# A change to a kernel

A Trainium2 kernel in raw Bass. Each change is traced through the code before it is run; then its result is given, and at the end why.

## The inputs

From the reference program:

~~~python
D_MODEL = 1024
BATCH = 1
SEQ = 128
DEPTH = 1
DEC_BATCH = 1
DEC_SEQ = 1024
PAST_LEN = 128
GRID_W = 64
RWKV_HEADS = 8
RWKV_HEAD_DIM = 64
RWKV_WIDTH = RWKV_HEADS * RWKV_HEAD_DIM
DECAY_LORA = 64
ICLR_LORA = 64
GATE_LORA = 128
N_DIRS = 2
FOURIER_GROUPS = 4
FOURIER_GROUP_DIM = 128
FOURIER_WIDTH = FOURIER_GROUPS * FOURIER_GROUP_DIM
N_BRANCHES = 2
D_FF = 2816
N_MOD = 9
NORM_EPS = 1e-6
GN_EPS = 64e-5
OFF_WD = 3 * RWKV_WIDTH
OFF_AD = OFF_WD + N_DIRS * DECAY_LORA
OFF_GD = OFF_AD + N_DIRS * ICLR_LORA
OFF_F = OFF_GD + GATE_LORA
OFF_GATE = OFF_F + FOURIER_WIDTH
PROJ_W = OFF_GATE + N_BRANCHES * D_MODEL
kernel_name = "hybrid_rwkv7_fnet_macaron_diffusion_step"
_drawn_inputs = setup_inputs
def setup_inputs(seed: int = 0) -> dict:
    key = jax.random.key(seed)
    ks = iter(jax.random.split(key, 40))
    nrm = lambda shape, s: jax.random.normal(next(ks), shape, jnp.float32) * s
    L, D = DEPTH, D_MODEL
    st_shape = (DEC_BATCH, DEPTH, RWKV_HEADS, RWKV_HEAD_DIM, RWKV_HEAD_DIM)
    conv = nrm((L, 3, 3 * RWKV_WIDTH), 0.2)
    conv = conv.at[:, 1].add(1.0)
    return {
        "x_prompt": nrm((BATCH, SEQ, D), 1.0),
        "x_sample": nrm((DEC_BATCH, DEC_SEQ, D), 1.0),
        "state_rwkv_fwd": nrm(st_shape, 0.5),
        "state_rwkv_bwd": nrm(st_shape, 0.5),
        "c": nrm((DEC_BATCH, D), 1.0),
        "c_ctx": nrm((D,), 1.0),
        "ada_w": nrm((L, D, N_MOD * D), 0.5 * D ** -0.5),
        "ada_b": nrm((L, N_MOD * D), 0.01),
        "norm_w": 1.0 + nrm((L, 3, D), 0.02),
        "ffn1_w13": nrm((L, D, 2 * D_FF), D ** -0.5),
        "ffn1_w2": nrm((L, D_FF, D), D_FF ** -0.5),
        "ffn2_w13": nrm((L, D, 2 * D_FF), D ** -0.5),
        "ffn2_w2": nrm((L, D_FF, D), D_FF ** -0.5),
        "w_in": nrm((L, D, PROJ_W), D ** -0.5),
        "gate_b": nrm((L, N_BRANCHES, D), 0.1),
        "conv_rkv": conv,
        "w0": nrm((L, N_DIRS, RWKV_WIDTH), 2.0) - 2.0,
        "w_up": nrm((L, N_DIRS, DECAY_LORA, RWKV_WIDTH), 0.5 * DECAY_LORA ** -0.5),
        "a0": nrm((L, N_DIRS, RWKV_WIDTH), 0.5),
        "a_up": nrm((L, N_DIRS, ICLR_LORA, RWKV_WIDTH), 0.5 * ICLR_LORA ** -0.5),
        "g_up": nrm((L, GATE_LORA, RWKV_WIDTH), GATE_LORA ** -0.5),
        "k_k": 0.85 + nrm((L, RWKV_WIDTH), 0.1),
        "k_a": 1.0 + nrm((L, RWKV_WIDTH), 0.1),
        "r_k": nrm((L, RWKV_HEADS, RWKV_HEAD_DIM), 0.1),
        "lnx_w": 1.0 + nrm((L, RWKV_WIDTH), 0.02),
        "lnx_b": nrm((L, RWKV_WIDTH), 0.02),
        "w_o_rwkv": nrm((L, RWKV_WIDTH, D), RWKV_WIDTH ** -0.5),
        "w_fourier": nrm((L, FOURIER_WIDTH, D), FOURIER_WIDTH ** -0.5),
        "w_out": nrm((L, D, D), D ** -0.5),
        "final_norm": 1.0 + nrm((D,), 0.02),
    }
def setup_inputs(seed=0):
    import zlib
    import numpy as np
    out = dict(_drawn_inputs(seed))
    spreads = {}
    factors = {'state_rwkv_fwd': 8.0,
     'state_rwkv_bwd': 8.0,
     'gate_b': 7.455,
     'lnx_w': 8.0,
     'lnx_b': 8.0,
     'final_norm': 2.932}
    for name, (base, spread) in spreads.items():
        noise = np.random.default_rng([zlib.crc32(name.encode()), seed]).standard_normal(out[name].shape)
        drawn = base * np.exp(spread * noise) if base else spread * noise
        out[name] = __import__('jax').numpy.asarray(drawn.astype(out[name].dtype))
    for name, factor in factors.items():
        out[name] = (out[name] * factor).astype(out[name].dtype)
    return out
~~~

## The kernel

This version passes the check below. Parts that the changes do not touch are left out, as marked.

~~~python
from contextlib import ExitStack, contextmanager
import numpy as np
import concourse.bass as bass
from concourse import mybir
ALU = mybir.AluOpType
ACT = mybir.ActivationFunctionType
F32 = mybir.dt.float32
F32R = mybir.dt.float32r
P = 128
D = 1024
KT = D // P
T_CTX = 128
T_LAT = 1024
T = T_CTX + T_LAT
CH = 384
NC = T // CH
F_TILES = 2816 // P
# ... lines 18 to 21 left out
FG, FD = 4, 128
# ... lines 23 to 25 left out
DEEP, LAG = 3, 2
# ... lines 27 to 42 left out
class Kit:
    def __init__(self, nc, ctx, dram):
        self.nc, self.ctx, self.dram = nc, ctx, dram
        self.banks = [ctx.enter_context(nc.psum_tensor(f"bank{b}", [P, 512], F32)) for b in range(8)]
        self.x = self.resident("x", [P, KT, T])
        self.vec = self.resident("vec", [P, PACK_W])
        self.mod = self.resident("mod", [P, 9, KT, 2])
        self.scale = self.resident("scale", [P, 3, KT, 2])
        self.gate = self.resident("gate", [P, 3, KT, 2])
        self.ones = self.resident("ones", [P, P])
        self.eps = self.resident("eps", [P, 2])
        self.passed = nc.alloc_semaphore("passed")
    def resident(self, name, shape, dt=F32):
        return self.ctx.enter_context(self.nc.sbuf_tensor(name, shape, dt))
    def sem(self, name):
        s = self.nc.alloc_semaphore(name)
        self.stage_sems.append(s)
        return s
# ... lines 61 to 69 left out
    def hold(self, eng, sem, value):
        eng.wait_ge(sem, value)
        eng.sem_inc(self.passed, 1)
# ... lines 73 to 98 left out
class Roots:
    SQ = 3
    def __init__(self, kit, ctx, tag, prev, banks, n_inv):
        self.kit, self.nc, self.prev, self.banks, self.n_inv = kit, kit.nc, prev, banks, n_inv
        buf = lambda name, shape: ctx.enter_context(kit.nc.sbuf_tensor(f"{name}_{tag}", shape, F32))
        self.sq = buf("square", [P, 2, self.SQ, CH])
        self.inv = buf("inv_rms", [P, n_inv, CH])
        self.sq_ready = [kit.sem(f"sq_ready_{o}_{tag}") for o in ("act", "pool")]
        self.stat_done, self.rms_ready, self.inv_ready = (kit.sem(f"{s}_{tag}") for s in (
            "stat_done", "rms_ready", "inv_ready"))
# ... lines 109 to 121 left out
        out, src = self.sq[:, owner, n % self.SQ], self.at(self.kit.x, k, c)
# ... lines 123 to 145 left out
class Following(Roots):
    opens = False
    def __init__(self, kit, ctx, n, h_hi, h_lo, prev, banks):
        super().__init__(kit, ctx, f"n{n}", prev, banks, 2)
        self.n, self.h_hi, self.h_lo = n, h_hi, h_lo
        buf = lambda name, shape: ctx.enter_context(kit.nc.sbuf_tensor(f"{name}_n{n}", shape, F32))
        xn, full = buf("x_normed", [P, DEEP, CH]), buf("h_full", [P, DEEP, CH])
        self.xn, self.full = ([v[:, i] for i in range(DEEP)] for v in (xn, full))
        self.scratch_width = (2 * self.SQ + 2 + 2 * DEEP) * CH
        self.xn_ready, self.hi_ready = kit.sem(f"xn_ready_n{n}"), kit.sem(f"hi_ready_n{n}")
        self.full_ready = [kit.sem(f"full_ready_{o}_n{n}") for o in ("act", "pool")]
        self.h_ready = [kit.sem(f"h_ready_{o}_n{n}") for o in ("pool", "dve")]
# ... lines 158 to 176 left out
        engine = self.nc.vector if m % 2 or m >= KT else self.nc.gpsimd
# ... lines 178 to 220 left out
    def high(self, act, m):
        c, k = divmod(m, KT)
        act.wait_ge(self.xn_ready, m + 1)
        for cond, a, b in segments(c):
            scale, shift = self.affine(c, k, cond)
# ... lines 226 to 228 left out
        if m % 2 == 0:
            self.full_free(act, m)
            for cond, a, b in segments(c):
                scale, shift = self.affine(c, k, cond)
# ... lines 233 to 284 left out
class Opening:
    opens = True
    QW = D // 4
    SUMS = {(0, 1): (0, 1), (1, 0): (2,)}
    MADE = {(0, 1): (0, 2), (1, 1): (1, 0), (1, 2): (1, 1)}
# ... lines 290 to 298 stand in the diff
        h_hi = ctx.enter_context(nc.sbuf_tensor(f"h_hi_{tag}", [P, KT, T], F32R))
        h_lo = ctx.enter_context(nc.sbuf_tensor(f"h_lo_{tag}", [P, KT, T], F32R))
        self.silu = ctx.enter_context(nc.sbuf_tensor("cond_silu", [P, KT, 2], F32))
        self.select = ctx.enter_context(nc.sbuf_tensor("select", [P, 2], F32))
        self.kit, self.n, self.h_hi, self.h_lo = kit, 0, h_hi, h_lo
        buf = lambda name, shape: scratch.enter_context(nc.sbuf_tensor(f"{name}_n0", shape, F32))
        self.sq = buf("square", [P, 3, 2, CH])
        self.inv = buf("inv_rms", [P, NC, CH])
        xn, full = buf("x_normed", [P, 2, CH]), buf("h_full", [P, 2, CH])
        past = self.sq[:].rearrange("p o b t -> p (o b t)")
        third = past[:, 0:D].rearrange("p (h x) -> p h x", h=2)
        self.rows = [rows[:, 0], rows[:, 1], third]
        self.xn = [xn[:, 0], xn[:, 1], past[:, D:D + CH]]
        self.full = [full[:, 0], full[:, 1], past[:, D + CH:D + 2 * CH]]
        self.sq_ready = [kit.sem(f"sq_ready_{o}_n0") for o in ("act", "dve", "pool")]
        (self.stat_done, self.rms_ready, self.inv_ready, self.xn_ready, self.hi_ready, self.full_ready,
         self.h_ready) = (kit.sem(f"{s}_n0") for s in (
             "stat_done", "rms_ready", "inv_ready", "xn_ready", "hi_ready", "full_ready", "h_ready"))
        self.order = [(0, k, k % 2) for k in range(KT)] + [(1, k, 2) for k in range(KT)] + [(2, k, 0) for k in range(KT)]
        names = ("vec_loaded", "select_loaded", "cond_cleared", "silu_ready", "ones_ready", "mod_rows_done",
                 "mod_rows_ready", "mod_turned", "section_added", "scale_ready", "gate_ready", "unit_step", "unit_ready",
                 "unit_turned")
        self.S = {q: kit.sem(q) for q in names}
        self.x_loaded = [kit.sem(f"x_loaded{j}") for j in range(KT // 2)]
        self.ada_loaded = [kit.sem(f"ada_loaded{i}") for i in range(3)]
        self.unit_loaded = kit.sem("unit_loaded")
# ... lines 325 to 332 left out
        self.acc, self.raw = buf("section_sum", [P, 2, 2, self.QW]), buf("ada_beside", [P, KT, self.QW])
# ... lines 334 to 339 left out
        kit = self.kit
# ... lines 341 to 399 left out
    def squares(self, owner, eng, c):
        mine = [m for m, (_, _, o) in enumerate(self.order) if o == owner]
        for i, m in enumerate(mine):
            chunk, k, _ = self.order[m]
# ... lines 404 to 408 left out
            out, src = self.sq[:, owner, i % 2], self.at(self.kit.x, k, c)
# ... lines 410 to 417 left out
        nc, kit, S = self.nc, self.kit, self.S
# ... lines 419 to 448 left out
        nc, kit, S = self.nc, self.kit, self.S
# ... lines 450 to 465 left out
    def sections(self, pool):
        pool.wait_ge(self.h_ready, NC * KT)
        pool.wait_ge(self.S["mod_turned"], 3)
        for u in range(self.UNITS):
            i, q = divmod(12 + u, 4)
            if u:
                pool.wait_ge(self.S["unit_step"], 16 * u)
# ... lines 473 to 478 stand in the diff
        self.nc.vector.tensor_tensor(self.kit.mod[:, i], self.kit.banks[self.TURN_BANK[i]][:, 0:2 * KT]
                                     .rearrange("p (m c) -> p m c", c=2),
                                     self.kit.vec[:, a + i * KT:a + (i + 1) * KT].rearrange("p (m c) -> p m c", c=1)
                                     .broadcast_to([P, KT, 2]), ALU.add).then_inc(self.S["section_added"], 1)
    def make_unit(self, dve, i, j):
        S = self.S
        dve.wait_ge(self.unit_loaded, i * 192 + (64 * j - 320))
        if not (isinstance(i, int) and i == 2 and j < 2):
# ... lines 487 to 506 left out
        nc, kit = self.nc, self.kit
# ... lines 508 to 513 left out
        kit = self.kit
# ... lines 515 to 529 left out
        nc, kit, S = self.nc, self.kit, self.S
# ... lines 531 to 560 left out
def hidden_stage(kit, tag, tiles, ku, w_up, w_down, norm, moving, combine, gate, prev=None, after=None):
    nc = kit.nc
    kinds = ("a", "b", "d")
    loaded = {q: kit.sem(f"w{q}_loaded_{tag}") for q in kinds}
    ahead = 1 if norm else 2
    d_loaded = [kit.sem(f"wd_loaded_{tag}{p}") for p in range(ahead)]
# ... lines 567 to 569 left out
    g32_ready, g_hi_ready, g_ready = (kit.sem(f"{s}_{tag}") for s in ("g32_ready", "g_hi_ready", "g_ready"))
    down_done, x_added = kit.sem(f"down_done_{tag}"), kit.sem(f"x_added_{tag}")
# ... lines 572 to 574 left out
    pairs = tiles // 2
    part = Part()
    part.tiles, part.pairs, part.up_done, part.x_added, part.g_ready, part.w_ready = \
        tiles, pairs, up_done, x_added, g_ready, w_ready
    with ExitStack() as ctx:
        buf = lambda name, shape, dt=F32: ctx.enter_context(nc.sbuf_tensor(f"{name}_{tag}", shape, dt))
# ... lines 581 to 598 left out
        if after:
            whi, wlo = {"b": split("whi_b")}, {"b": split("wlo_b")}
            act_out, g32 = buf("act_out", [P, 2, CH]), buf("g32", [P, 2, CH])
            raw = {q: buf(f"raw_{q}", [P, width[q]]) for q in "ba"}
        else:
            raw = {q: buf(f"raw_{q}", [P, width[q]]) for q in "ab"}
# ... lines 605 to 608 left out
        raw_d = buf("raw_d", [P, ahead, D])
# ... lines 610 to 615 left out
        g_hi, g_lo = [pair_of("g_hi", 0), g_hi1], [pair_of("g_lo", 0), g_lo1]
# ... lines 617 to 620 left out
        source = {"a": w_up[0], "b": w_up[1], "d": w_down}
        def sync(sp):
            def load(q, f, first=False, slot=0):
                if not first:
                    kit.hold(sp, w_ready[q], f - (ahead - 1 if q == "d" else 0))
                sp.dma_start(raw_of(q, slot), source[q][f])\
                    .then_inc(d_loaded[slot] if q == "d" else loaded[q], 16)
                if q == "d":
                    combine.load(sp, f, slot, first, g32_ready)
# ... lines 630 to 787 left out
        def tensor(pe):
            if norm_part:
                norm_part.tensor(pe)
            def up(i, par, c, early):
# ... lines 792 to 803 left out
            def half_up(par, c, j):
                q, slot, (hi, lo) = "ab"[j], (3 * par + c) % 2, moving[j]
                for k in range(ku):
                    cols, toks = slice(k * P, (k + 1) * P), slice(c * CH, (c + 1) * CH)
# ... lines 808 to 823 left out
            def down(i, c, first=False, stats=None):
# ... lines 825 to 827 left out
                for d in range(KT):
                    if not (first and c == 0 and d < 4):
                        pe.wait_ge(x_added, i * 24 + (c * 8 + d - 3))
                    cols = slice(d * P, (d + 1) * P)
# ... lines 832 to 868 left out
        prev.follow = norm_part
    return part
class SwiGLU:
    on_pool = False
    def __init__(self, nc):
        self.nc = nc
    def setup(self, ctx):
        pass
    def load(self, sp, f, slot, first, g32_ready):
        pass
    def scalar(self, act, a, out):
# ... lines 880 to 889 stand in the diff
    return hidden_stage(kit, tag, F_TILES, KT, (kit.dram[w13][0], kit.dram[w13][1]), kit.dram[w2], norm, None,
                        SwiGLU(kit.nc), n, prev)
C4 = 288
N4 = T // C4
HALF = KT // 2
def quarter_segments(t):
    return [(0, 0, T_CTX), (1, T_CTX, C4)] if t == 0 else [(1, 0, C4)]
class Tile:
    def __init__(self, i, par, p, plain=False):
        self.i, self.par, self.p, self.plain = i, par, p, plain
        self.plains = p if plain else p + 1
    def n(self, per, plain, add=0):
        return self.i * (2 * per) + (self.par * per + (plain - per) * self.plains + add)
def need(eng, sem, value):
    if not isinstance(value, int) or value > 0:
        eng.wait_ge(sem, value)
A11, S2, A22, S3, S1, A12, S4 = range(7)
B11, T2, T4, T3, T1, B21, B22 = range(7)
# ... lines 908 to 918 stand in the diff
    s_ready, g32_ready, g_hi_ready, g_ready = twin("silu_ready"), twin("g32_ready"), twin("g_hi_ready"), twin("g_ready")
# ... lines 920 to 933 stand in the diff
        g_hi, g_lo = buf("g_hi", [P, 2, 2, C4], F32R), buf("g_lo", [P, 2, 2, C4], F32R)
        p1, u3, s0, u2 = buf("p1", [P, C4]), buf("u3", [P, C4]), buf("silu_a", [P, C4]), buf("u2", [P, 2, C4])
        buf("past_work", [P, 864])
        raw_d = buf("raw_d", [P, 2, D])
# ... lines 938 to 985 stand in the diff
            pair(i, 0)
        load_down(pairs - 1, F_TILES - 2)
        pair(pairs, 1, True)
        load_down(pairs, 0)
        with sp.Fori(pairs + 1, 2 * pairs) as i:
            pair(i, 1)
            load_down(i, i * 2 - F_TILES)
    def given(eng, t, k):
        eng.wait_ge(prev.x_added, (prev.pairs - 1) * 24 + ((t * C4 + C4 - 1) // CH) * 8 + k + 1)
    def square(eng, owner, t, i):
# ... lines 996 to 1000 left out
        elif i == 0:
            for r in ((B11, T1, B21, T4) if t == 2 else (T3, T2, B22)):
                eng.wait_ge(right_ready[r], 2 if r == T1 else 1)
# ... lines 1004 to 1008 left out
    def affine(eng, owner, t, i):
        k = 2 * i + owner
        eng.wait_ge(s["xn_ready"], t * 2 + k // HALF + 1)
        for cond, a, b in quarter_segments(t):
            scale, shift = kit.scale[:, n, k, cond:cond + 1], kit.mod[:, 3 * n, k, cond:cond + 1]
# ... lines 1014 to 1031 left out
    def stats(pe, t):
# ... lines 1033 to 1036 left out
        for k in range(KT):
            pe.wait_ge(sq_ready[k % 2], t * 4 + k // 2 + 1)
            nc.tensor.matmul(bank[STATS_BANK[t]], kit.ones[:], full[:, t % 2, k],
                             start=(k == 0), stop=(k == KT - 1)).then_inc(s["stat_done"], 1)
# ... lines 1041 to 1043 left out
    def block_high(act, r, p):
        first = r == T1
        for half in range(2):
            act.wait_ge(full_ready[half], p * 8 + (2 if r == B11 else 4 if r == B21 else 6 if first else 8))
        right_free(act, r, p)
        nc.scalar.activation(right_hi[:, r], full[:, 1, lower] if first else block[r], ACT.Copy)\
            .then_inc(right_hi_ready[r], 1)
    def block_low(dve, r, p):
        first = r == T1
        dve.wait_ge(right_hi_ready[r], rights(p, r) + 1)
        nc.vector.tensor_tensor(right_lo[:, r], full[:, 1, lower] if first else block[r], right_hi[:, r].bitcast(F32),
                                ALU.subtract).then_inc(right_ready[r], 1)
    def sum_high(act, r, p):
        if r == T3:
            act.wait_ge(s["t3_summed"], p + 1)
        else:
            act.wait_ge(s["t_summed"], p * 3 + (T1, T2, T4).index(r) + 1)
# ... lines 1061 to 1079 stand in the diff
        nc.vector.tensor_tensor(full[:, 0, upper], full[:, 0, upper], full[:, 1, upper], ALU.subtract)\
            .then_inc(s["t_summed"], 1)
    def t3_sum(pool, p):
        for half in range(2):
            pool.wait_ge(full_ready[half], p * 8 + 8)
        pool.wait_ge(s["t_summed"], p * 3 + 1)
        pool.wait_ge(right_ready[T1], p * 2 + 1)
        nc.gpsimd.tensor_tensor(full[:, 1, lower], full[:, 1, upper], full[:, 1, lower], ALU.subtract)\
# ... lines 1088 to 1101 stand in the diff
                elif j in DIRECT:
# ... lines 1103 to 1109 stand in the diff
            nc.scalar.activation(p1[:], bank[0], ACT.Copy).then_inc(s["p1_ready"], 1)
        def silu_first(t):
            act.wait_ge(s["up_done"], t.n(7, 4, 1 if t.plain else 6))
            need(act, g_ready[0], t.n(1, 1))
            nc.scalar.activation(s0[:], bank[0], ACT.Silu).then_inc(s_ready[0], 1)
        def silu_second(t):
# ... lines 1116 to 1122 stand in the diff
                nc.scalar.activation(at, at, ACT.Silu).then_inc(s_ready[1], 1)
        def g_high(t):
            act.wait_ge(g32_ready[0], t.n(1, 1, 1))
# ... lines 1126 to 1141 stand in the diff
            high(S4, t, before)
            first_product(t)
            g_high_second(t.i - 1)
            high(A11, u, t)
            if sq is not None:
                for i in range(4):
                    square(act, 0, sq, i)
            high(S2, u, t)
            high(A22, u, t)
# ... lines 1151 to 1156 left out
        def odd(t, u, before, aff=None):
# ... lines 1158 to 1242 left out
        high(S1, t1, t0)
        sum_high(act, T1, 1)
        odd(t1, Tile(pairs + 1, 0, 1), t0)
        with act.Fori(pairs + 1, 2 * pairs - 1) as i:
            pair(i, 1)
        i = 2 * pairs - 1
        pair(i, 1, None, True)
        silu_second(Tile(i, 1, 1))
        down_high(i, 1)
# ... lines 1252 to 1258 stand in the diff
        for d in range(4):
            add(1, d)
        dve.wait_ge(prev.up_done, prev.tiles * 3)
        for j in (A11, A12, S1, A22):
# ... lines 1263 to 1278 left out
    def vector(dve):
        def add_to_x(i, t, d, p):
            dve.wait_ge(s["down_done"], i * 16 + (t * 8 + d + 1))
# ... lines 1282 to 1286 left out
        def g_first(t):
# ... lines 1288 to 1293 left out
            nc.vector.tensor_tensor(s0[:], s0[:], at, ALU.mult).then_inc(g32_ready[0], 1)
        def g_second(t):
            at = bank[1] if t.plain else u3[:]
            dve.wait_ge(s_ready[1], t.n(1, 1, 1))
            if t.plain:
                dve.wait_ge(s["up_done"], t.n(7, 4, 4))
            else:
                dve.wait_ge(s["c22_ready"], t.n(1, 0, 1))
            nc.vector.tensor_tensor(u2[:, t.par], u2[:, t.par], at, ALU.mult).then_inc(g32_ready[1], 1)
        def g_low(t):
            dve.wait_ge(g_hi_ready[0], t.n(1, 1, 1))
# ... lines 1305 to 1335 stand in the diff
            nc.vector.tensor_tensor(u2[:, t.par], bank[2], u2[:, t.par], ALU.add).then_inc(s["c12_ready"], 1)
        def even(t, u, before):
            i, p = t.i - 1, t.p
            g_second(before)
            down_low(i, 1)
            low(dve, S4, t)
            add_to_x(i, 0, 0, p)
            g_low_second(i)
            low(dve, A11, u)
# ... lines 1345 to 1362 left out
        def odd(t, u, before, down=True, made=None):
# ... lines 1364 to 1427 left out
        odd(t1, Tile(1, 0, 0), t0, down=False)
# ... lines 1429 to 1467 left out
        with dve.Fori(pairs + 1, 2 * pairs - 1) as i:
# ... lines 1469 to 1474 left out
        g_low_second(i)
        for d in range(1, KT):
# ... lines 1477 to 1496 stand in the diff
        made(0, square)
        made(1, square)
# ... lines 1499 to 1519 stand in the diff
            if fresh:
                pe.wait_ge(right_ready[j], rights(t.p, j) + (2 if j == T1 else 1))
            if j == 0:
                pe.wait_ge(s_ready[0], t.n(1, 1))
            elif j == 1:
                pe.wait_ge(*((g32_ready[1], t.n(1, 1)) if after_plain else (s["u3_ready"], t.n(1, 0))))
            elif j == 2:
                pe.wait_ge(*((g32_ready[0], t.n(1, 1)) if after_plain else (s["c21_ready"], t.n(1, 0))))
            elif j == 3:
                pe.wait_ge(s["u2_ready"], t.n(1, 0, 1))
            elif j == 4:
                pe.wait_ge(*((s_ready[1], t.n(1, 1)) if after_plain else (s["c12_ready"], t.n(1, 0))))
            elif j == 5:
                pe.wait_ge(s["p1_ready"], t.n(1, 0, 1))
            else:
                pe.wait_ge(s["c22_ready"], t.n(1, 0, 1))
            products(bank[BANK_OF[j]], ((j, j),), OPENS[j]).then_inc(s["up_done"], 1)
        def products(out, terms, opens):
            for a, (j, r) in enumerate(terms):
                for k in range(HALF):
                    cols = slice(k * P, (k + 1) * P)
# ... lines 1541 to 1545 left out
        def plain(t, half):
            if half == 0:
                for j in (A11, A12):
                    pe.wait_ge(left_ready[j], left_count(t, j) + 1)
                for r in (B11, B21):
                    pe.wait_ge(right_ready[r], rights(t.p, r) + 1)
                need(pe, s_ready[0], t.n(1, 1))
                products(bank[0], ((A11, B11), (A12, B21)), True).then_inc(s["up_done"], 1)
                for j in (S1, A22):
                    pe.wait_ge(left_ready[j], left_count(t, j) + 1)
                need(pe, s["c21_ready"], t.n(1, 0))
                if t.p:
                    pe.wait_ge(s["rms_ready"], 4)
                products(bank[3], ((S1, B11), (A22, B21)), True).then_inc(s["up_done"], 1)
            else:
                for r in (T1, B22):
                    pe.wait_ge(right_ready[r], rights(t.p, r) + 1)
                need(pe, s["c12_ready"], t.n(1, 0))
                products(bank[2], ((A11, T1), (A12, B22)), True).then_inc(s["up_done"], 1)
                need(pe, s["u3_ready"], t.n(1, 0))
# ... lines 1566 to 1574 stand in the diff
                for m, (w, v) in enumerate(((wd_lo, g_hi), (wd_hi, g_lo), (wd_hi, g_hi))):
                    mm = nc.tensor.matmul(bank[4 + d % 4], w[:, par, cols], v[:, par, t],
                                          start=(par == 0 and m == 0), stop=(par == 1 and m == 2))
            mm.then_inc(s["down_done"], 1)
        def folded(t, i=None, after_plain=False, summed=None, follow=None):
            for j in range(7):
                if j == 2 and summed is not None and t.par:
                    pe.wait_ge(s["rms_ready"], summed + 1)
                product(t, j, after_plain, after_plain)
# ... lines 1584 to 1589 left out
        def pair(i, p, summed=None):
# ... lines 1591 to 1617 left out
    part.s, part.full, part.inv, part.right_ready, part.down_at = s, full, inv, right_ready, 2 * pairs * 16
    front = Part()
    front.beside_vector, front.stats = beside_vector, stats
    prev.follow = front
    return part
def folded_final(kit, out, prev):
# ... lines 1624 to 1626 left out
    stat_done, rms_ready, inv_ready = (kit.sem(f"fn_{q}") for q in ("stat_done", "rms_ready", "inv_ready"))
    full, inv, s = prev.full, prev.inv, prev.s
    bank = [kit.banks[b][:, 0:C4] for b in range(8)]
# ... lines 1630 to 1662 left out
    def scale(dve, t, k):
# ... lines 1664 to 1696 left out
    prev.follow = Part()
    prev.follow.beside_vector, prev.follow.stats_beside = beside_vector, lambda pe: stats(pe, 0)
    return stage
class Constants:
    def __init__(self, kit, ctx):
        self.squares = ctx.enter_context(kit.nc.sbuf_tensor("squares", [P, 2, P], F32))
        self.ident, self.pair_ones = self.squares[:, 0], self.squares[:, 1]
        self.one_minus_ka = ctx.enter_context(kit.nc.sbuf_tensor("one_minus_ka", [P, CT], F32))
# ... lines 1705 to 1708 left out
def projection(kit, mix, x_saved, cst, kd_sum, streams, v_back, g_last, prev):
    nc = kit.nc
    saved = kit.sem("x_saved")
    loaded = [kit.sem(f"win_loaded{p}") for p in range(2)]
# ... lines 1713 to 1720 left out
    S = {q: kit.sem("wo_" + q) for q in names}
# ... lines 1722 to 1736 left out
        buf = lambda name, shape, dt=F32: ctx.enter_context(nc.sbuf_tensor(name, shape, dt))
        h_hi, h_lo = buf("h_hi_mix", [P, KT, T], F32R), buf("h_lo_mix", [P, KT, T], F32R)
        lora, padded, lora_w = buf("wo_lora", [P, 2, T]), buf("u_padded", [P, 2, T + 4]), buf("wo_lora_w", [P, 2, W])
        raw = buf("raw_in", [P, 2, D])
# ... lines 1741 to 1753 left out
        bank = kit.banks
# ... lines 1755 to 2112 left out
            def sums(kc, c):
                pe.wait_ge(S["kk_squared"], kc + 1)
                pe.wait_ge(S["lam_ready"], 6 * kc)
                pe.wait_ge(S["a_ready"], 6 * kc)
                if c == 2:
                    pe.wait_ge(S["kk_rooted"], kc * NC + 1)
                nc.tensor.matmul(bank[6 + c % 2][:, 0:CH], cst.pair_ones, sq[:, part(c)], start=True, stop=True)\
                    .then_inc(S["kk_summed"], 1)
# ... lines 2121 to 2162 left out
    prev.follow = norm
# ... lines 2164 to 2174 left out
    S = {q: kit.sem("sc_" + q) for q in names}
# ... lines 2176 to 2185 left out
        buf = lambda name, shape, dt=F32: ctx.enter_context(nc.sbuf_tensor("sc_" + name, shape, dt))
# ... lines 2187 to 2199 left out
        bank = kit.banks
# ... lines 2201 to 2252 left out
        prev.follow_loads = first_loads
# ... lines 2254 to 2702 left out
        buf = lambda name, shape, dt=F32: ctx.enter_context(nc.sbuf_tensor(name, shape, dt))
# ... lines 2704 to 2711 left out
        bank = lambda m, q: kit.banks[4 * (m % 2) + q][:, 0:CH]
# ... lines 2713 to 2735 left out
            def sums(m):
                if m >= 2:
                    pe.wait_ge(s["rooted"], m - 1)
                nc.tensor.matmul(bank(m, 0), cst.pair_ones, at(o, m), start=True, stop=True).then_inc(s["mean_done"], 1)
# ... lines 2740 to 2849 left out
class Waves:
    def __init__(self, kit, before):
        nc = kit.nc
        buf = lambda name, shape: before.enter_context(nc.sbuf_tensor(name, shape, F32))
        self.g = buf("fo_g", [P, 8, FG * FD])
        self.g_ctx, self.g_left = buf("fo_g_ctx", [P, 2, FG, FD]), buf("fo_g_left", [P, FG * FD])
    def matrices(self, kit, ctx):
# ... lines 2857 to 2859 left out
        ctx.enter_context(kit.nc.sbuf_tensor("fo_dft_rest", [P, DFT_W - DFT_LEFT], F32))
# ... lines 2861 to 2867 left out
        buf = lambda name, shape, dt=F32: ctx.enter_context(nc.sbuf_tensor(name, shape, dt))
        dft, dft_lo, g, g_left = waves.dft, waves.dft_lo, waves.g, waves.g_left
        dft_hi, left_rows = buf("fo_dft_hi", [P, DFT_LEFT], F32R), buf("fo_left_rows", [P, 512], F32R)
        g_hi, g_lo = buf("fo_g_hi", [P, 8, FG * FD], F32R), buf("fo_g_lo", [P, 8, FG * FD], F32R)
        left_hi, left_lo = buf("fo_left_hi", [P, FG * FD], F32R), buf("fo_left_lo", [P, FG * FD], F32R)
        ctx_out = buf("fo_ctx_out", [P, FG * T_CTX])
        odd, whole = buf("fo_odd", [P, 2, 512]), buf("fo_whole", [P, 2, T_LAT])
        bank = kit.banks
        ORDER = [4, 5, 6, 7, 0, 1, 2, 3]
        cols = lambda i: slice(512 * i, 512 * i + 512)
# ... lines 2878 to 2984 left out
    part.s, part.before = s, prev.s
    return part
class Merge:
    on_pool = True
    def __init__(self, kit, mix):
        self.kit, self.nc, self.mix = kit, kit.nc, mix
        self.left, self.right = kit.sem("gated_a"), kit.sem("gated_b")
        self.loaded = [kit.sem(f"gates_loaded{p}") for p in range(2)]
# ... lines 2993 to 2995 left out
    def load(self, sp, f, slot, first, g32_ready):
        if not first:
            self.kit.hold(sp, g32_ready, f * 3 - 3)
        for b in range(2):
            sp.dma_start(self.gates[:, slot, b], self.mix[f + (J_GATE + KT * b)]).then_inc(self.loaded[slot], 16)
# ... lines 3001 to 3022 left out
def final_norm(kit, out, prev):
    nc = kit.nc
    scaled, stored = kit.sem("fn_scaled"), kit.sem("fn_stored")
    with ExitStack() as ctx:
# ... lines 3027 to 3029 left out
        def scale(dve, m):
# ... lines 3031 to 3068 left out
    prev.follow = norm
    return stage
def program(nc, dram, y_out, states_out):
    scratch = lambda name, shape, dt=F32: nc.dram_tensor(name, shape, dt).ap()
    mix, x_saved = scratch("mix", (J_END, P, T)), scratch("x_saved", (KT, P, T))
# ... lines 3074 to 3085 stand in the diff
                second = projection(kit, mix, x_saved, cst, kd_sum, streams, v_back, g_last, first)
                third = scans(kit, cst, streams, (mix[2 * CT:3 * CT], v_back), n_blocks, x_blocks, o, g_last,
                              dram["states"], states_out, second)
                run(nc, [first, second, third])
        half_of = lambda branch: [mixer.enter_context(nc.sbuf_tensor(f"{branch}_{q}", [P, CT, T], F32R))
                                  for q in ("hi", "lo")]
        halves = [half_of("rwkv")]
        with ExitStack() as before:
            waves = Waves(kit, before)
        halves.append(half_of("fourier"))
        with kit.stage():
            with ExitStack() as ctx_fourier:
                waves.matrices(kit, ctx_fourier)
                of_heads = head_norm(kit, cst, mix, o, kd_sum, *halves[0], waves)
# ... lines 3100 to 3106 stand in the diff
    out = np.zeros((P, MASK_W), np.float32)
    out[:, M_WITHIN] = np.concatenate([s < t, s <= t], 1)
    out[:, M_EYE] = s == t
# ... lines 3110 to 3140 left out
def kernel(x_prompt, x_sample, state_rwkv_fwd, state_rwkv_bwd, c, c_ctx, ada_w, ada_b, norm_w, ffn1_w13, ffn1_w2,
# ... lines 3142 to 3151 left out
    def w13(w):
# ... lines 3153 to 3173 left out
    dram = {n: nc.dram_tensor("in_" + n, v.shape, F32, kind="ExternalInput").ap() for n, v in arrays.items()}
# ... lines 3175 to 3182 left out
~~~

## The check

Each version is built for the chip and then run in the instruction-level simulator with its race detector on. The run must end, and the outputs must be finite and agree with the reference within bounds. A version can fail by a data race, a semaphore race, a deadlock, NaN or inf, wrong values, a read of memory that it has not written, or a refusal by the build. The simulator fills memory that was never written with NaN and refuses most reads of bytes that still belong to an earlier tile.

## Change 1, to the kernel above

~~~diff
--- before.py
+++ after.py
@@ -290,9 +290,10 @@
     AT, UNITS = 384, 24
     PAIRS = (2, 10)
     TURN_BANK = (7, 4, 7)
-    def __init__(self, kit, ctx, scratch, tag):
+    def __init__(self, kit, ctx, scratch, tag, summed, tile_sums):
         nc = kit.nc
-        self.nc = nc
+        self.nc, self.summed, self.tile_sums = nc, summed, tile_sums
+        self.sum_step, self.sums_begun = kit.sem("sum_step"), 0
         with ExitStack() as before:
             self.first = before.enter_context(nc.sbuf_tensor("ada_first", [P, 2, 4, 2, D], F32))
             rows = before.enter_context(nc.sbuf_tensor("mod_rows", [P, 2, 2, D // 2], F32))
@@ -473,6 +474,44 @@
             for g in range(4):
                 pool.dma_start(self.raw[:, 2 * g:2 * g + 2],
                                self.kit.dram["ada_w"][i, g, :, :, q * self.QW:(q + 1) * self.QW]).then_inc(self.unit_loaded, 16)
+            self.sum_tiles(pool, u)
+        for step in range(self.UNITS, F_TILES + 5):
+            self.sum_tiles(pool, step)
+        pool.wait_ge(self.sum_step, self.sums_begun * 16)
+    def sum_tiles(self, pool, step):
+        a, b = self.summed[0], self.summed[1]
+        low, up = slice(0, D // 2), slice(D // 2, D)
+        S1, S2, S3, S4 = (self.tile_sums[j] for j in range(4))
+        if self.sums_begun:
+            pool.wait_ge(self.sum_step, self.sums_begun * 16)
+        def move(out, src, add=False):
+            if add:
+                ins = pool.dma_start(out, src, accum_op=ALU.add)
+            else:
+                ins = pool.dma_start(out, src)
+            ins.then_inc(self.sum_step, 16)
+            self.sums_begun += 1
+        tile = lambda late: step - late if 0 <= step - late < F_TILES else None
+        f = tile(0)
+        if f is not None:
+            move(S1[f], b[f, :, low])
+            move(S3[f], b[f, :, low])
+        f = tile(1)
+        if f is not None:
+            move(S1[f], b[f, :, up], True)
+            move(S3[f], a[f, :, low], True)
+        f = tile(2)
+        if f is not None:
+            move(S2[f], S1[f])
+        f = tile(3)
+        if f is not None:
+            move(S2[f], a[f, :, low], True)
+        f = tile(4)
+        if f is not None:
+            move(S4[f], S2[f])
+        f = tile(5)
+        if f is not None:
+            move(S4[f], a[f, :, up], True)
     def add_section(self, dve, i):
         a = PACK["ada_b"][0]
         dve.wait_ge(self.S["mod_turned"], i + 1)
@@ -880,10 +919,10 @@
         return self.nc.scalar.activation(out, a, ACT.Silu)
     def vector(self, dve, pair, par, n, c, b, act_out, g32, g32_ready):
         self.nc.vector.tensor_tensor(g32, act_out, b, ALU.mult).then_inc(g32_ready, 1)
-def ffn(kit, tag, n, w13, w2, prev=None):
+def ffn(kit, tag, n, w13, w2, prev=None, tile_sums=None):
     def norm(ctx, scratch):
         if prev is None:
-            return Opening(kit, ctx, scratch, tag)
+            return Opening(kit, ctx, scratch, tag, kit.dram["ffn2_w13"], tile_sums)
         h_hi = ctx.enter_context(kit.nc.sbuf_tensor(f"h_hi_{tag}", [P, KT, T], F32R))
         h_lo = ctx.enter_context(kit.nc.sbuf_tensor(f"h_lo_{tag}", [P, KT, T], F32R))
         return Following(kit, scratch, n, h_hi, h_lo, prev, (0, 2, 4))
@@ -908,11 +947,11 @@
 BANK_OF = (0, 1, 3, 1, 2, 0, 2)
 OPENS = (True, True, True, False, True, False, False)
 DIRECT = (A11, A22, S1, A12)
-def folded_ffn(kit, tag, n, w13, w2, prev):
+def folded_ffn(kit, tag, n, w13, w2, tile_sums, prev):
     nc = kit.nc
     pairs = F_TILES // 2
     names = ("up_done", "down_done", "x_added", "p1_ready", "u2_ready", "u3_ready", "c21_ready", "c22_ready", "c12_ready",
-             "lower_loaded", "b_loaded", "upper_loaded", "d_loaded", "wd_hi", "wd_ready", "stat_done", "rms_ready",
+             "d_loaded", "wd_hi", "wd_ready", "stat_done", "rms_ready",
              "inv_ready", "xn_ready", "t_summed", "t3_summed")
     s = {q: kit.sem(f"{q}_{tag}") for q in names}
     twin = lambda q: [kit.sem(f"{q}{j}_{tag}") for j in range(2)]
@@ -920,14 +959,13 @@
     sq_ready, full_ready = twin("sq_ready"), twin("full_ready")
     left_hi_ready, left_ready = ([kit.sem(f"{q}{j}_{tag}") for j in range(7)] for q in ("left_hi", "left_ready"))
     right_hi_ready, right_ready = ([kit.sem(f"{q}{j}_{tag}") for j in range(7)] for q in ("right_hi", "right_ready"))
-    sum_ready = {j: kit.sem(f"sum_ready{j}_{tag}") for j in (S1, S2, S3, S4)}
+    loaded = [kit.sem(f"left_loaded{j}_{tag}") for j in range(7)]
     part = Part()
     with ExitStack() as ctx:
         buf = lambda name, shape, dt=F32: ctx.enter_context(nc.sbuf_tensor(f"{name}_{tag}", shape, dt))
         right_hi, right_lo = buf("right_hi", [P, 7, HALF, C4], F32R), buf("right_lo", [P, 7, HALF, C4], F32R)
         full, inv = buf("h_full", [P, 2, KT, C4]), buf("inv_rms", [P, 2, C4])
-        tmp = {j: buf(f"sum{j}", [P, HALF * P]) for j in (S1, S2, S4)}
-        raw_lower, raw_b, raw_upper = (buf(f"raw_{q}", [P, w]) for q, w in (("lower", D // 2), ("b", D), ("upper", D // 2)))
+        raw = buf("raw", [P, 7, HALF * P])
         left_hi, left_lo = buf("left_hi", [P, 7, HALF * P], F32R), buf("left_lo", [P, 7, HALF * P], F32R)
         buf("past_left", [P, 584])
         wd_hi, wd_lo = buf("wd_hi", [P, 2, D], F32R), buf("wd_lo", [P, 2, D], F32R)
@@ -938,48 +976,37 @@
     bank = [kit.banks[b][:, 0:C4] for b in range(8)]
     x_at = lambda k, t: kit.x[:, k, t * C4:(t + 1) * C4]
     lower, upper = slice(0, HALF), slice(HALF, KT)
-    source = {A11: raw_lower[:], A12: raw_upper[:], A22: raw_b[:, D // 2:D], S3: raw_b[:, 0:D // 2],
-              S1: tmp[S1][:], S2: tmp[S2][:], S4: tmp[S4][:]}
     block = {B11: full[:, 0, lower], B21: full[:, 0, upper], B22: full[:, 1, upper],
              T1: full[:, 0, lower], T4: full[:, 0, upper], T3: full[:, 1, lower], T2: full[:, 1, upper]}
-    left_from = lambda u, j: raw_b[:, 0:D // 2] if u.plain and j == S1 else source[j]
     left_count = lambda u, j: u.n(1, 1 if j in DIRECT else 0)
     rights = lambda p, r: 2 * p if r == T1 else p
     STATS_BANK = (0, 2, 3, 3)
     def sync(sp):
         up_a, up_b = kit.dram[w13][0], kit.dram[w13][1]
-        def hold(sem, value):
-            if not isinstance(value, int) or value > 0:
-                kit.hold(sp, sem, value)
-        def load(u, f, after_plain=False):
-            hold(left_ready[A11], u.n(1, 1))
-            if not after_plain:
-                hold(sum_ready[S2], u.n(1, 0))
-                hold(sum_ready[S3], u.n(1, 0))
-            sp.dma_start(raw_lower[:], up_a[f, :, 0:D // 2]).then_inc(s["lower_loaded"], 16)
-            hold(left_ready[A22], u.n(1, 1))
-            if after_plain:
-                hold(left_ready[S1], u.n(1, 1))
-            else:
-                hold(left_ready[S3], u.n(1, 0))
-                hold(sum_ready[S1], u.n(1, 0))
-            sp.dma_start(raw_b[:], up_b[f]).then_inc(s["b_loaded"], 16)
-            hold(left_ready[A12], u.n(1, 1))
-            if not after_plain:
-                hold(sum_ready[S4], u.n(1, 0))
-            sp.dma_start(raw_upper[:], up_a[f, :, D // 2:D]).then_inc(s["upper_loaded"], 16)
+        def load(u, f):
+            low, up = slice(0, D // 2), slice(D // 2, D)
+            source = {A11: up_a[f, :, low], A12: up_a[f, :, up], A22: up_b[f, :, up],
+                      S1: up_b[f, :, low] if u.plain else tile_sums[0, f], S2: tile_sums[1, f], S3: tile_sums[2, f],
+                      S4: tile_sums[3, f]}
+            for j in DIRECT if u.plain else range(7):
+                before = left_count(u, j)
+                if not isinstance(before, int) or before:
+                    kit.hold(sp, left_ready[j], before)
+                sp.dma_start(raw[:, j], source[j]).then_inc(loaded[j], 16)
         def load_down(i, f):
-            hold(s["wd_ready"], i * 4)
+            if not isinstance(i, int) or i:
+                kit.hold(sp, s["wd_ready"], i * 2)
             for par in range(2):
                 sp.dma_start(raw_d[:, par], kit.dram[w2][f + par]).then_inc(s["d_loaded"], 16)
         def pair(i, p, first=False):
             load(Tile(i, 0, p, first), (i - pairs * p) * 2)
-            load(Tile(i, 1, p), (i - pairs * p) * 2 + 1, first)
+            load(Tile(i, 1, p), (i - pairs * p) * 2 + 1)
         sp.wait_ge(prev.up_done, prev.tiles * 3)
         sp.wait_ge(prev.w_ready["d"], prev.tiles)
+        sp.wait_ge(prev.g_ready, prev.pairs * 6)
         load(Tile(0, 0, 0, True), 0)
         load_down(0, 0)
-        load(Tile(0, 1, 0), 1, True)
+        load(Tile(0, 1, 0), 1)
         pair(1, 0)
         with sp.Fori(2, pairs) as i:
             load_down(i - 1, i * 2 - 2)
@@ -1061,19 +1088,20 @@
         if r == T1:
             act.wait_ge(s["up_done"], Tile(p * pairs, 0, p, True).n(7, 4, 3))
             act.wait_ge(s["up_done"], Tile(p * pairs, 0, p, True).n(7, 4, 4))
-        nc.scalar.activation(right_hi[:, r], block[r], ACT.Copy).then_inc(right_hi_ready[r], 1)
+        nc.scalar.activation(right_hi[:, r], block[r], ACT.Copy, scale=-1.0 if r == T1 else 1.0)\
+            .then_inc(right_hi_ready[r], 1)
     def sum_low(dve, r, p):
         dve.wait_ge(right_hi_ready[r], rights(p, r) + (2 if r == T1 else 1))
-        nc.vector.tensor_tensor(right_lo[:, r], block[r], right_hi[:, r].bitcast(F32),
-                                ALU.subtract).then_inc(right_ready[r], 1)
+        nc.vector.scalar_tensor_tensor(right_lo[:, r], block[r], -1.0 if r == T1 else 1.0, right_hi[:, r].bitcast(F32),
+                                       ALU.mult, ALU.subtract).then_inc(right_ready[r], 1)
     def t_sums(dve, p):
         dve.wait_ge(right_ready[B11], p + 1)
-        nc.vector.tensor_tensor(full[:, 0, lower], full[:, 1, lower], full[:, 0, lower], ALU.subtract)\
+        nc.vector.tensor_tensor(full[:, 0, lower], full[:, 1, lower], full[:, 0, lower], ALU.add)\
             .then_inc(s["t_summed"], 1)
         dve.wait_ge(right_ready[B22], p + 1)
         dve.wait_ge(s["t_summed"], p * 3 + 1)
         dve.wait_ge(s["t3_summed"], p + 1)
-        nc.vector.tensor_tensor(full[:, 1, upper], full[:, 1, upper], full[:, 0, lower], ALU.subtract)\
+        nc.vector.tensor_tensor(full[:, 1, upper], full[:, 0, lower], full[:, 1, upper], ALU.subtract)\
             .then_inc(s["t_summed"], 1)
         dve.wait_ge(right_ready[B21], p + 1)
         dve.wait_ge(s["t_summed"], p * 3 + 2)
@@ -1088,14 +1116,7 @@
             .then_inc(s["t3_summed"], 1)
     def scalar(act):
         def high(j, u, v=None):
-            if j == A11:
-                act.wait_ge(s["lower_loaded"], u.n(16, 16, 16))
-            elif j == A12:
-                act.wait_ge(s["upper_loaded"], u.n(16, 16, 16))
-            elif j == A22 or u.plain:
-                act.wait_ge(s["b_loaded"], u.n(16, 16, 16))
-            else:
-                act.wait_ge(sum_ready[j], u.n(1, 0, 1))
+            act.wait_ge(loaded[j], u.n(16, 16 if j in DIRECT else 0, 16))
             if v is not None:
                 if not v.plain:
                     act.wait_ge(s["up_done"], v.n(7, 4, j + 1))
@@ -1103,7 +1124,7 @@
                     act.wait_ge(s["up_done"], v.n(7, 4, 3 if j in (A11, A12) else 4))
                 else:
                     need(act, s["up_done"], v.n(7, 4))
-            nc.scalar.activation(left_hi[:, j], left_from(u, j), ACT.Copy).then_inc(left_hi_ready[j], 1)
+            nc.scalar.activation(left_hi[:, j], raw[:, j], ACT.Copy).then_inc(left_hi_ready[j], 1)
         def first_product(t):
             act.wait_ge(s["up_done"], t.n(7, 4, 1))
             act.wait_ge(g32_ready[0], t.n(1, 1))
@@ -1116,7 +1137,7 @@
             at = u2[:, t.par]
             if t.plain:
                 act.wait_ge(s["up_done"], t.n(7, 4, 3))
-                need(act, g_ready[1], t.n(1, 1))
+                need(act, g_ready[1], t.i)
                 nc.scalar.activation(at, bank[2], ACT.Silu).then_inc(s_ready[1], 1)
             else:
                 act.wait_ge(s["c12_ready"], t.n(1, 0, 1))
@@ -1126,16 +1147,14 @@
             need(act, s["down_done"], t.i * 16 - 8)
             nc.scalar.activation(g_hi[:, t.par, 0], s0[:], ACT.Copy).then_inc(g_hi_ready[0], 1)
         def g_high_second(i):
-            for par in range(2):
-                act.wait_ge(g32_ready[1], i * 2 + (par + 1))
-                need(act, s["down_done"], i * 16)
-                nc.scalar.activation(g_hi[:, par, 1], u2[:, par], ACT.Copy).then_inc(g_hi_ready[1], 1)
+            act.wait_ge(g32_ready[1], i * 2 + 2)
+            need(act, s["down_done"], i * 16)
+            nc.scalar.activation(g_hi[:, :, 1], u2[:], ACT.Copy).then_inc(g_hi_ready[1], 1)
         def down_high(i, h):
             act.wait_ge(s["d_loaded"], i * 32 + 32)
             need(act, s["down_done"], i * 16 - (4 if h == 0 else 0))
-            for par in range(2):
-                cols = slice(h * D // 2, (h + 1) * D // 2)
-                nc.scalar.activation(wd_hi[:, par, cols], raw_d[:, par, cols], ACT.Copy).then_inc(s["wd_hi"], 1)
+            cols = slice(h * D // 2, (h + 1) * D // 2)
+            nc.scalar.activation(wd_hi[:, :, cols], raw_d[:, :, cols], ACT.Copy).then_inc(s["wd_hi"], 1)
         def even(t, u, before, sq=None):
             silu_second(before)
             down_high(t.i - 1, 1)
@@ -1252,7 +1271,7 @@
         g_high_second(i)
     def low(dve, j, u):
         dve.wait_ge(left_hi_ready[j], left_count(u, j) + 1)
-        nc.vector.tensor_tensor(left_lo[:, j], left_from(u, j), left_hi[:, j].bitcast(F32), ALU.subtract)\
+        nc.vector.tensor_tensor(left_lo[:, j], raw[:, j], left_hi[:, j].bitcast(F32), ALU.subtract)\
             .then_inc(left_ready[j], 1)
     def beside_vector(dve, add):
         t0 = Tile(0, 0, 0, True)
@@ -1305,31 +1324,28 @@
             nc.vector.tensor_tensor(g_lo[:, t.par, 0], s0[:], g_hi[:, t.par, 0].bitcast(F32), ALU.subtract)\
                 .then_inc(g_ready[0], 1)
         def g_low_second(i):
-            for par in range(2):
-                dve.wait_ge(g_hi_ready[1], i * 2 + (par + 1))
-                nc.vector.tensor_tensor(g_lo[:, par, 1], u2[:, par], g_hi[:, par, 1].bitcast(F32), ALU.subtract)\
-                    .then_inc(g_ready[1], 1)
+            dve.wait_ge(g_hi_ready[1], i + 1)
+            nc.vector.tensor_tensor(g_lo[:, :, 1], u2[:], g_hi[:, :, 1].bitcast(F32), ALU.subtract).then_inc(g_ready[1], 1)
         def down_low(i, h):
-            for par in range(2):
-                cols = slice(h * D // 2, (h + 1) * D // 2)
-                dve.wait_ge(s["wd_hi"], i * 4 + (2 * h + par + 1))
-                nc.vector.tensor_tensor(wd_lo[:, par, cols], raw_d[:, par, cols], wd_hi[:, par, cols].bitcast(F32),
-                                        ALU.subtract).then_inc(s["wd_ready"], 1)
+            cols = slice(h * D // 2, (h + 1) * D // 2)
+            dve.wait_ge(s["wd_hi"], i * 2 + (h + 1))
+            nc.vector.tensor_tensor(wd_lo[:, :, cols], raw_d[:, :, cols], wd_hi[:, :, cols].bitcast(F32),
+                                    ALU.subtract).then_inc(s["wd_ready"], 1)
         def second_sum(t):
             dve.wait_ge(s["up_done"], t.n(7, 4, 2))
             dve.wait_ge(s["p1_ready"], t.n(1, 0, 1))
-            need(dve, g_ready[1], t.i * 2)
-            nc.vector.tensor_tensor(u2[:, t.par], bank[1], p1[:], ALU.add).then_inc(s["u2_ready"], 1)
+            need(dve, g_ready[1], t.i)
+            nc.vector.tensor_tensor(u2[:, t.par], bank[1], p1[:], ALU.subtract).then_inc(s["u2_ready"], 1)
         def third_sum(t):
             dve.wait_ge(s["up_done"], t.n(7, 4, 4))
-            nc.vector.tensor_tensor(u3[:], bank[1], p1[:], ALU.add).then_inc(s["u3_ready"], 1)
+            nc.vector.tensor_tensor(u3[:], bank[1], p1[:], ALU.subtract).then_inc(s["u3_ready"], 1)
         def c21(t):
             dve.wait_ge(s["u3_ready"], t.n(1, 0, 1))
             nc.vector.tensor_tensor(p1[:], bank[3], u3[:], ALU.add).then_inc(s["c21_ready"], 1)
         def c22(t):
             dve.wait_ge(s["up_done"], t.n(7, 4, 5))
             dve.wait_ge(s["c21_ready"], t.n(1, 0, 1))
-            nc.vector.tensor_tensor(u3[:], bank[2], u3[:], ALU.add).then_inc(s["c22_ready"], 1)
+            nc.vector.scalar_tensor_tensor(u3[:], bank[2], -1.0, u3[:], ALU.mult, ALU.subtract).then_inc(s["c22_ready"], 1)
         def c12(t):
             dve.wait_ge(s["up_done"], t.n(7, 4, 7))
             dve.wait_ge(s["u2_ready"], t.n(1, 0, 1))
@@ -1477,20 +1493,6 @@
             add_to_x(i, 0, d, 1)
         part.follow.beside_vector(dve, lambda d: add_to_x(i, 1, d, 1))
     def gpsimd(pool):
-        def sums(u):
-            a, b1, b2 = raw_lower[:], raw_b[:, 0:D // 2], raw_b[:, D // 2:D]
-            pool.wait_ge(s["b_loaded"], u.n(16, 16, 16))
-            need(pool, left_ready[S1], u.n(1, 1))
-            nc.gpsimd.tensor_tensor(tmp[S1][:], b1, b2, ALU.add).then_inc(sum_ready[S1], 1)
-            pool.wait_ge(s["lower_loaded"], u.n(16, 16, 16))
-            pool.wait_ge(sum_ready[S1], u.n(1, 0, 1))
-            nc.gpsimd.tensor_tensor(b1, a, b1, ALU.subtract).then_inc(sum_ready[S3], 1)
-            need(pool, left_ready[S2], u.n(1, 0))
-            nc.gpsimd.tensor_tensor(tmp[S2][:], tmp[S1][:], a, ALU.subtract).then_inc(sum_ready[S2], 1)
-            pool.wait_ge(s["upper_loaded"], u.n(16, 16, 16))
-            need(pool, left_ready[S4], u.n(1, 0))
-            pool.wait_ge(sum_ready[S2], u.n(1, 0, 1))
-            nc.gpsimd.tensor_tensor(tmp[S4][:], raw_upper[:], tmp[S2][:], ALU.subtract).then_inc(sum_ready[S4], 1)
         def made(t, f):
             for i in range(4):
                 f(pool, 1, t, i)
@@ -1499,21 +1501,9 @@
         made(0, affine)
         made(1, affine)
         t3_sum(pool, 0)
-        sums(Tile(0, 1, 0))
-        sums(Tile(1, 0, 0))
         made(2, square)
-        sums(Tile(1, 1, 0))
-        with pool.Fori(2, pairs - 1) as i:
-            sums(Tile(i, 0, 0))
-            sums(Tile(i, 1, 0))
-        sums(Tile(pairs - 1, 0, 0))
         made(3, square)
-        sums(Tile(pairs - 1, 1, 0))
         t3_sum(pool, 1)
-        sums(Tile(pairs, 1, 1))
-        with pool.Fori(pairs + 1, 2 * pairs) as i:
-            sums(Tile(i, 0, 1))
-            sums(Tile(i, 1, 1))
     def tensor(pe):
         def product(t, j, after_plain=False, fresh=False):
             pe.wait_ge(left_ready[j], left_count(t, j) + 1)
@@ -1566,9 +1556,9 @@
                 products(bank[1], ((S1, T1), (A22, B22)), True).then_inc(s["up_done"], 1)
         def down(i, t, d):
             if d == 0:
-                pe.wait_ge(g_ready[t], i * 2 + 2)
+                pe.wait_ge(*((g_ready[1], i + 1) if t else (g_ready[0], i * 2 + 2)))
             if t == 0 and d % 4 == 0:
-                pe.wait_ge(s["wd_ready"], i * 4 + (2 + d // 2))
+                pe.wait_ge(s["wd_ready"], i * 2 + (1 + d // 4))
             need(pe, s["x_added"], i * 16 + (t * 8 + d - 3))
             cols = slice(d * P, (d + 1) * P)
             for par in range(2):
@@ -3074,12 +3064,13 @@
     streams, v_back = scratch("streams", (2, 4, CT, P, T)), scratch("v_back", (CT, P, T))
     n_blocks = scratch("n_blocks", (2 * NTT, HEADS, 2, 4, 16, 16))
     x_blocks = scratch("x_blocks", (2 * NTT, 2, 64, 256))
+    tile_sums = scratch("tile_sums", (4, F_TILES, P, D // 2))
     with ExitStack() as ctx:
         kit = Kit(nc, ctx, dram)
         mixer = ExitStack()
         with ExitStack() as decays:
             with kit.stage():
-                first = ffn(kit, "ffn1", 0, "ffn1_w13", "ffn1_w2")
+                first = ffn(kit, "ffn1", 0, "ffn1_w13", "ffn1_w2", tile_sums=tile_sums)
                 cst = Constants(kit, mixer)
                 o, kd_sum = kit.x[:, 0:CT], kit.x[:, CT:KT]
                 g_last = decays.enter_context(nc.sbuf_tensor("g_last", [P, 2, CT, T // CK], F32))
@@ -3100,7 +3091,7 @@
                 mixed = fourier(kit, waves, *halves[1], x_saved, of_heads)
             merged = merge(kit, mix, halves, mixed)
             mixer.close()
-            last = folded_ffn(kit, "ffn2", 2, "ffn2_w13", "ffn2_w2", merged)
+            last = folded_ffn(kit, "ffn2", 2, "ffn2_w13", "ffn2_w2", tile_sums, merged)
             run(nc, [of_heads, mixed, merged, last, folded_final(kit, y_out, last)])
 def mask_array():
     s, t = np.arange(P)[:, None] % CK, np.arange(CK)[None, :]
~~~

### Trace

1. Inventory, in diff order.
- `Opening.__init__`: two new arguments, semaphore `sum_step`, counter `sums_begun`.
- `sections` and `sum_tiles`: Pool DMAs into DRAM `tile_sums`, six late steps per tile.
- `ffn`: passes `ffn2_w13` and `tile_sums`.
- `folded_ffn` names and buffers: `lower_loaded`, `b_loaded`, `upper_loaded`, `sum_ready`, `tmp` and three raws go; `loaded[7]` and `raw` [P,7,512] come.
- `sync`: seven loads per tile, `wd_ready` i*2, new wait on `prev.g_ready`.
- `sum_high`, `sum_low`, `t_sums`: T1 and T2 change sign.
- `high`, `low`: read `raw[:, j]`.
- `silu_second`, `g_high_second`, `down_high`, `g_low_second`, `down_low`, `down`: both halves per instruction, counts halved.
- `second_sum`, `third_sum`, `c22`: new signs.
- `gpsimd`: `sums` removed.
- `program`: `tile_sums` (4,22,128,512).

2. Is every DRAM sum built on finished data? In one step, tile f gets the copies to S1 and S3, f-1 the adds, f-2 `S2 <- S1`, f-3 `S2 += a low`, f-4 `S4 <- S2`, f-5 `S4 += a up`. All six touch different f. Step 0 starts 2 DMAs; step 1 first waits 32 and starts 4, total 6; step 2 waits 96. From step 5 to 21 there are 8 each. The 176 moves give 2816. The Trainium skill's DMA page says an accumulate holds nothing between its read and write, and that only the full semaphore total proves landing; `pool.wait_ge(self.sum_step, self.sums_begun * 16)` is always the full total of everything begun, so no intermediate value is trusted.

3. Does the last tile finish? Tile 21 with lateness 5 falls in step 26; the calls cover 0..23 and 24..26 (`range(self.UNITS, F_TILES + 5)`). The final wait asks for 2816. Accumulation is issued from Pool, the queue that supports it, with equal fp32 [128,512] shapes. `tile_sums` is read in another `kit.stage()`, and Pool holds until all has landed.

4. Algebra. Let A11, A12 be the halves of a, A21, A22 of b. DRAM now holds S1=A21+A22, S2=S1+A11, S3=A11+A21, S4=S2+A12. This is the Winograd form with row 1 of A negated, where S3 and S4 come out with flipped sign.

5. Right side: `full[:,0,lower]` becomes B11+B12. `scale=-1.0` and the -1.0 in `sum_low` make the product operand -(B11+B12). T2 = B11+B12-B22, T4 = B21-T2, T3 = B22-B12 unchanged. That is column 2 negated, with T3 and T4 flipped. The flips of S3 and T3 cancel.

6. Outputs. U2 = S2·T2 - A11·B11, matching `bank[1], p1, subtract`. Bank 1 then adds S3·T3, and u3 subtracts p1 again. C21 = bank3 + u3, since bank 3 is A22(B21-T2). C22 must be -(u3 + S1·T1): `bank[2], -1.0, u3, mult, subtract` gives that. C12 = u2 + S1·T1 + S4·B22.
Check on the A11·B11 term in C12: S2·T2 gives +1, p1 gives -1, S1·T1 none; total 0, correct. On A11·B12: S2·T2 gives +1, so 1. On A11·B22: S2·T2 gives -1 and S4·B22 +1; zero. A12·B22 is 1. On A21·B11: +1 from S2·T2, -1 from S1·T1; zero. Correct.
C21, on A11·B11: +1 (S2·T2) -1; on A11·B12: +1 -1 (S3·T3); on A21·B11: +1, correct. The plain tile's B12 still goes through `block_high`, which carries no scale.

7. Operand rules. `c22` has one PSUM input and one SBUF input, within the PSUM page's limit of one PSUM tensor. `sum_low` reads only SBUF. The two-half instructions use [P,2,288] and [P,2,512] patterns on both sides, in range and of equal shape.

8. Space: old buffers 3*2048 + 2048 + 4096 + 2048 = 14336 bytes; new 7*2048 = 14336. Following offsets stay. Semaphores: 7 names out, 7 in here, one more in the opening stage.

9. Slot cycle of `raw`. Tile(0,0,plain) loads slots 0,2,4,5, all before-counts 0. Tile(0,1): direct slots wait `left_ready` 1, slots 1,3,6 have count 0+1-1=0. Tile(1,0): direct 2, others 1. Tile(11,0,plain) has direct 22; Tile(11,1) has others 23-2=21, and 21 folded tiles precede it. `high` waits at 16 for Tile(0,1) S2: 16+(0-16)*1+16=16, correct. Each reload follows `low`, the last reader, so one DMA at most is in flight per `loaded[j]`.

10. Is `left_hi` still protected from the previous `low` now that `sum_ready` is gone? The chain is `low` → `left_ready` → sync hold → DMA → `loaded[j]` → `high`. PE readers are covered by the retained `v` waits. Closed.

11. Does the old `tmp` region hold merge data when a DMA fills it? Pool formerly wrote it late. Offset is 32256*2+18432+2304 = 85248 to 91392. Merge's full layout is left out; among its late buffers are `act_out` and `g32`, read until the g split. `sp.wait_ge(prev.g_ready, prev.pairs * 6)` addresses those: two tiles times three chunks per pair. The increments are in omitted lines. The Scalar engine's `high` might sit before the last g split and close a cycle; that order is also omitted, though `beside_vector` opens with last-pair adds of chunk 1. No printed line shows a fault.

12. Down counts. `wd_ready` gets 2 per pair: d=0 waits 2i+1, d=4 waits 2i+2. `down_low` waits 2i+h+1. `load_down(1)` waits 2, met by `down_low(0,1)` in `even(Tile(1,0))`, whose weights come from the already issued pair(1,0). For i=21 d=4: 44 = 22*2. Half 0 still waits `down_done` i*16-4, half 1 i*16.

13. Second-half g: `g_high_second(i)` waits `g32_ready[1]` 2i+2, so both `u2` halves are final. `g_low_second` adds one, `second_sum` of pair i+1 waits i+1, plain silu at pair 11 waits 11, `down` with t=1 waits i+1. All agree.

14. Pool with `sums` removed reaches `made(2, square)` and `made(3, square)` early. Tile 2 overwrites `full[:,0]` after `right_ready` of B11, T1 (2), B21, T4. Tile 3 overwrites `full[:,1]` after T3, T2, B22. The T4 sum reads `full[:,1,upper]`; Pool has already waited for T4 before tile 2. Does x hold merge's third chunk by then? T4 is made by Vector, which also does merge's adds; the exact order is in left-out lines, but nothing printed contradicts it. `t3_sum(pool, 1)` keeps its own `full_ready` 16, `t_summed` 4 and T1 3 waits.

15. Weighing: signs, counts and slot reuse all close. The riskiest access is the early DMA into the former `tmp` bytes, closed by the `prev.g_ready` wait as far as printed lines show. A residual risk remains in hidden merge order. The forecast is a pass.

Verdict before the run: it passes the check (chance of passing: 77 in 100).

### Result

The version passed the check. It also gave the right result on a Trainium2 chip.

## Why change 1 passed

A near version failed with a data race:

~~~text
RaceCondition: Single-core race (core 0)
WRITE(raw_ffn2) without proper synchronization with prior op READ(g32_merge) which is DVE instruction #2151, but this WRITE is only synchronized with DVE instructions through #2142. The current op is SDMA packets on HWDGE queue of SP (qSPDynamicHW) engines 0,1,2,3,4,5,6,7,8,9,10,11,12,13,14,15 (#586 on engine 0).
Prior Instruction I-18183 : DVE TensorTensor wait:S[g_hi_ready_merge]>=23 out=[dt.float32r@g_lo1_merge_set+384:[[1152, 128], [1, 384]]] in=[dt.float32@g32_merge_set:[[768, 128], [1, 384]], dt.float32@g_hi1_merge_set+384:[[1152, 128], [1, 384]]] op=AluOpType.subtract  update:S[g_ready_merge]++1
[cut]
~~~

From that version to this one:

~~~diff
--- before.py
+++ after.py
@@ -1004,4 +1004,5 @@
         sp.wait_ge(prev.up_done, prev.tiles * 3)
         sp.wait_ge(prev.w_ready["d"], prev.tiles)
+        sp.wait_ge(prev.g_ready, prev.pairs * 6)
         load(Tile(0, 0, 0, True), 0)
         load_down(0, 0)
~~~

The riskiest place is the new `raw` buffer. It starts at 32256·2 + 18432 + 2304 = 85248 bytes, where `tmp` began. The old SP loads started only at 91392. `tmp` was written later by Pool, after `t3_sum(pool, 0)` and its waits; that these covered merge's last reads is likely, since the merge lines are left out. Now `load(Tile(0, 0, 0, True), 0)` fills slot A11 by DMA first.

`prev.up_done` and `prev.w_ready["d"]` cover merge's up products and down weights, not its last splits of g. The near version lacks only `sp.wait_ge(prev.g_ready, prev.pairs * 6)`. Its message names the pair: an SP write of `raw_ffn2` against DVE #2151 reading `g32_merge`, with the write ordered only through DVE #2142. That subtract waits for `g_hi_ready_merge` 23 and increments `g_ready_merge`. With 8 merge tiles, 4 pairs give 4·6 = 24, so the added wait requires every g split, that one included.

The rule, from the message, is that a DMA may overwrite reused bytes only when ordered after their last reader. The code supplies that order by a completion count. The signs, the `left_ready` holds and the halved counts also agree, as the passing run and the chip result bear out.

The trace in hindsight. Step 11 decided it: it found the former `tmp` bytes, named `g32` and gave the `prev.g_ready` wait as the cover. Its offsets 85248 and 91392 recount correctly.

Step 1 is false in three places. "seven loads per tile": a plain tile loads four, by `for j in DIRECT if u.plain else range(7)`. "both halves per instruction" for `silu_second` and `down`: `silu_second` still writes only `u2[:, t.par]`, and `down` only changes its wait counts. Its "T1 and T2 change sign" is also wrong as worded: the old code made B12-B11 and B22-B12+B11, the new one makes -(B11+B12) and B11+B12-B22, so only single terms change sign, as step 5 has it. None of these affected the forecast.

Steps 11 and 14 rested on left-out lines for merge's layout and order. The near run confirms the `g32` overlap; the pass settles both doubts about a cycle and about x in the simulator, and the chip run gave the right result.

To carry over. When a DMA-filled buffer moves onto bytes formerly written later by a compute engine, find the last reader of the previous stage's buffers there and the wait on the DMA's issuing queue that covers its completion.
